# Attention and feed-forward block, then latent-attention and gated-recurrence layers

A Trainium2 kernel in Tile, and a series of changes to it. Each change is traced through the code, then its result is given.

The kernel takes 1024 tokens of width 1024 through an attention and feed-forward block and then a second block of two layers, in five phases that each have their own SBUF pool and PSUM banks. Most matmul operands are fp32 values split into F32R high and low parts; projection weights pass through the `wr`, `wh` and `wl` tags of the persistent `base` pool, and from the second phase on the feature-major activations `h2T` and `xT` live in eight `t2` slots. Intermediates such as `tok`, `sg` and `qm` go through DRAM scratch tiles. Python generators driven by `run` and `interleave` fix the code order of the work. The framework derives dependencies and semaphores from the tile accesses, and a tile waits for a slot of its tag until an earlier owner's accesses are done.

## The inputs

The reference program's inputs, by name, type and shape:

~~~text
x: float32 [1, 1024, 1024]
mem: float32 [1, 256, 1024]
norm_mix: float32 [1, 1024]
w_in: float32 [1, 1024, 6656]
w_gate: float32 [1, 1024, 3072]
b_gate: float32 [1, 3072]
a_q_norm: float32 [1, 64]
a_k_norm: float32 [1, 64]
a_lambda_q1: float32 [1, 64]
a_lambda_k1: float32 [1, 64]
a_lambda_q2: float32 [1, 64]
a_lambda_k2: float32 [1, 64]
a_subln: float32 [1, 128]
b_q_norm: float32 [1, 128]
b_k_norm: float32 [1, 128]
mem_norm: float32 [1, 1024]
w_mem_kv: float32 [1, 1024, 1024]
c_q_norm: float32 [1, 128]
c_k_norm: float32 [1, 128]
w_branch: float32 [1, 3, 512, 1024]
w_out: float32 [1, 1024, 1024]
norm_ffn: float32 [1, 1024]
w_ffn_gate: float32 [1, 1024, 2816]
w_ffn_up: float32 [1, 1024, 2816]
w_ffn_down: float32 [1, 2816, 1024]
mem_2: float32 [1, 256, 1024]
positions_2: int32 [1, 1024]
mla_w_in_2: float32 [1, 1024, 1952]
mla_q_norm_2: float32 [1, 384]
mla_w_uq_2: float32 [1, 384, 1152]
mla_kv_norm_2: float32 [1, 256]
mla_w_ukv_2: float32 [1, 256, 1536]
lru_w_in_2: float32 [1, 1024, 2048]
lru_conv_w_2: float32 [1, 4, 768]
lru_conv_b_2: float32 [1, 768]
lru_w_rgate_2: float32 [1, 12, 64, 64]
lru_b_rgate_2: float32 [1, 768]
lru_w_igate_2: float32 [1, 12, 64, 64]
lru_b_igate_2: float32 [1, 768]
lru_lambda_2: float32 [1, 768]
w_mem_kv_2: float32 [2, 1024, 512]
w_out_2: float32 [2, 1024, 1024]
ln_g_2: float32 [2, 1024]
ln_b_2: float32 [2, 1024]
~~~

## The kernel

This version passes the check below. Parts that the changes do not touch are left out, as marked.

~~~python
import math
from contextlib import contextmanager
from itertools import chain, islice
import concourse.bass as bass
import concourse.tile as tile
from concourse import mybir
from concourse.masks import make_identity
F32 = mybir.dt.float32
F32R = mybir.dt.float32r
F16 = mybir.dt.float16
I32 = mybir.dt.int32
AF = mybir.ActivationFunctionType
ALU = mybir.AluOpType
AX = mybir.AxisListType
PSUM = bass.MemoryType.PSUM
DRAM = bass.MemoryType.DRAM
P = 128
T = 1024
D = 1024
NTB = T // P
DFF = 2816
EPS = 1e-6
ALPHA = 4.0 ** 0.25
LAMBDA_INIT = 0.8 - 0.6 * math.exp(-0.3 * 0)
SLOPES_A = [2.0 ** (-8.0 * i / 4) for i in range(1, 5)]
SLOPES_B = [2.0 ** (-8.0 * i / 12) for i in range(1, 13)]
DILATION = [1, 4, 16]
MASKED = -(2.0 ** 100)
INV_FREQ = [
    float.fromhex(s)
    for s in (
        "0x1.0000000000000p+0", "0x1.1feb340000000p-1", "0x1.43d1360000000p-2", "0x1.6c310e0000000p-3",
        "0x1.99999a0000000p-4", "0x1.ccab860000000p-5", "0x1.030dc40000000p-5", "0x1.235a720000000p-6",
        "0x1.47ae140000000p-7", "0x1.7089380000000p-8", "0x1.9e7c6e0000000p-9", "0x1.d22a500000000p-10",
        "0x1.0624de0000000p-10", "0x1.26d42c0000000p-11", "0x1.4b96be0000000p-12", "0x1.74eea60000000p-13",
    )
]
def two_pi_parts(n, bits):
    from fractions import Fraction
    two_pi = Fraction(6283185307179586476925286766559005768394, 10 ** 39)
    parts = []
    for i in range(n):
        e = math.floor(math.log2(float(two_pi)))
        q = Fraction(2) ** (e - bits + 1)
        v = (two_pi // q) * q if i < n - 1 else Fraction(float(two_pi))
        parts.append(float(v))
        two_pi -= v
    return parts
class Kernel:
    def __init__(self, tc, ins, out):
        self.tc, self.nc, self.I, self.out = tc, tc.nc, ins, out
        self.n = 0
    BASE = {"wr": 2, "wh": 4, "wl": 4, "st1": 10, "st2": 8, "st4": 8, "st8": 4, "st8i": 1, "st12": 2, "lw": 1}
    PHASES = [
        {"pa": 9, "pe": 6, "px": 2, "hl": 2, "nm": 2, "sq": 2, "oa": 1, "bb": 1, "bst": 3, "bcs": 2, "gt": 2, "ev": 3},
        {"pa": 9, "pe": 8, "px": 4, "nm": 2, "sq": 1, "ev": 4},
        {"ct": 10, "u": 4, "hl": 8, "nm": 2, "ev": 2, "rp": 1, "kr": 2},
        {"pb": 8, "e": 2, "u": 4, "hl": 3, "nm": 2, "ev": 2, "av": 1},
        {"pb": 8, "u": 8, "gb": 2, "hl": 2, "nm": 4, "ev": 3, "bns": 2, "av": 1},
    ]
    BANKS = [
        {"mm": 3, "sc": 2, "tr": 2, "pv": 1},
        {"mm": 6, "tr": 2},
        {"mm": 5, "tr": 2, "pv": 1},
        {"mm": 1, "sc": 2, "tr": 2, "pv": 1},
        {"mm": 3, "sc": 1, "tr": 2, "pv": 1},
    ]
    @contextmanager
    def phase(self, i):
        with self.tc.tile_pool(name=f"p{i}", bufs=1) as self.work, self.tc.tile_pool(
            name=f"ps{i}", bufs=1, space=PSUM
        ) as self.psp:
            self.bufs, self.banks = self.PHASES[i], self.BANKS[i]
            yield
    def name(self, s):
        self.n += 1
        return f"{s}{self.n}"
    def sb(self, tag, shape, dtype=F32):
        pool, bufs = (self.base, self.BASE) if tag in self.BASE else (self.work, self.bufs)
        return pool.tile(list(shape), dtype, name=self.name(tag), tag=tag, bufs=bufs[tag])
    def pa(self, shape=(P, 1024), dtype=F32):
        return self.sb("pa", shape, dtype)
    def pb(self, shape=(P, 1024), dtype=F32):
        return self.sb("pb", shape, dtype)
    def pe(self, shape=(P, 1024), dtype=F32):
        return self.sb("pe", shape, dtype)
    def px(self, shape=(P, 1024), dtype=F32):
        return self.sb("px", shape, dtype)
    def hl(self):
        t = self.sb("hl", (P, 2, 512), F32R)
        return t, t[:, 0, :], t[:, 1, :]
    def ev(self, shape=(P, 512), dtype=F32):
        return self.sb("ev", shape, dtype)
    def t2(self, name):
        return self.tp.tile([P, 4, 512], F32R, name=self.name(name), tag="t2", bufs=8)
    def st(self, n):
        return self.sb(f"st{n}", (P, n))
    def ps(self, tag):
        return self.psp.tile([P, 512], F32, name=self.name(tag), tag=tag, bufs=self.banks[tag])
    def ps2(self, tag):
        return self.psp.tile([P, 1024], F32, name=self.name(tag), tag=tag, bufs=self.banks[tag])
    def scratch(self, shape, s="scr"):
        nm = self.name(s)
        return self.dram.tile(list(shape), F32, name=nm, tag=nm)
    def dma(self, out, in_):
        self.nc.sync.dma_start(out=out, in_=in_)
    def split(self, h, l, src, scale=None):
        nc = self.nc
        if scale is None:
            nc.scalar.copy(h, src)
            nc.vector.tensor_sub(l, src, h.bitcast(F32))
        else:
            nc.scalar.activation(out=h, in_=src, func=AF.Copy, scale=scale)
            nc.vector.scalar_tensor_tensor(
                out=l, in0=src, scalar=scale, in1=h.bitcast(F32), op0=ALU.mult, op1=ALU.subtract
            )
    def weights(self, parts, a, b, eng=None):
        n = a * b
        ts = [self.sb(tag, (P, 1024), dt) for tag, dt in (("wr", F32), ("wh", F32R), ("wl", F32R))]
        raw, hi, lo = [t[:, :n].rearrange("p (a b) -> p a b", a=a) for t in ts]
        for dst, src in parts:
            self.dma(dst(raw), src)
        self.nc.scalar.copy(ts[1][:, :n], ts[0][:, :n])
        (eng or self.weight_lo).tensor_tensor(
            out=ts[2][:, :n], in0=ts[0][:, :n], in1=ts[1][:, :n].bitcast(F32), op=ALU.subtract
        )
        return hi, lo
    def slab(self, w, c0, n=128):
        k = w.shape[0] // P
        h, l = self.weights([(lambda t: t, w.rearrange("(k p) m -> p k m", p=P)[:, :, c0:c0 + n])], k, n)
        return [(h[:, i, :], l[:, i, :]) for i in range(k)]
    def pieces(self, w, c0, n, eng=None, order=None):
        k = w.shape[0] // P
        out = {}
        for i in order or range(0, k, 2):
            m = min(2, k - i)
            src = w[i * P:(i + m) * P, c0:c0 + n].rearrange("(k p) m -> p k m", p=P)
            h, l = self.weights([(lambda t: t, src)], m, n, eng)
            out.update({i + j: (h[:, j, :], l[:, j, :]) for j in range(m)})
        return out
    def mm3(self, out, pairs):
        terms = [t for (ah, al), (bh, bl) in pairs for t in ((ah, bh), (ah, bl), (al, bh))]
        self.mmf(out, terms)
    def mmw(self, out, pairs, side, first):
        if not first:
            return self.mm3(out, pairs)
        head, tail = [], []
        for (ah, al), (bh, bl) in pairs:
            head += [(ah, bh), (al, bh) if side else (ah, bl)]
            tail.append((ah, bl) if side else (al, bh))
        self.mmf(out, head + tail)
    def mmf(self, out, pairs, stop=True):
        n = len(pairs)
        for i, (a, b) in enumerate(pairs):
            self.nc.tensor.matmul(out, lhsT=a, rhs=b, start=(i == 0), stop=(stop and i == n - 1))
    def rstd(self, ss, n, d):
        nc = self.nc
        r = self.st(n)
        nc.gpsimd.tensor_scalar(r, ss, 1.0 / d, EPS, op0=ALU.mult, op1=ALU.add)
        nc.gpsimd.tensor_tensor(out=r, in0=r, in1=self.neghalf.to_broadcast([P, n]), op=ALU.pow)
        return r
    def row_rstd(self, x, d):
        ss = self.st(2)
        for i in range(2):
            junk = self.sb("sq", (P, 512))
            self.nc.scalar.activation(
                out=junk[:, :d // 2], in_=x[:, i * d // 2:(i + 1) * d // 2], func=AF.Square, accum_out=ss[:, i:i + 1]
            )
        s1 = self.st(1)
        self.nc.gpsimd.tensor_tensor(out=s1, in0=ss[:, 0:1], in1=ss[:, 1:2], op=ALU.add)
        return self.rstd(s1, 1, d)
    def transpose4(self, srcs, rows=P):
        ps = self.ps("tr")
        for j, s in enumerate(srcs):
            self.nc.tensor.transpose(ps[:rows, j * P:(j + 1) * P], s, self.ident)
        return ps
    def to_fm(self, src, dst, tb):
        for half in range(2):
            ps = self.transpose4([src[:, (half * 4 + j) * P:(half * 4 + j + 1) * P] for j in range(4)])
            v = ps.rearrange("p (c t) -> p c t", c=4)
            h, l = dst(half, tb)
            self.split(h, l, v)
    def constants(self):
        nc, c, I = self.nc, self.cst, self.I
        self.ident = c.tile([P, P], F32, name="ident")
        make_identity(nc, self.ident)
        self.neghalf = c.tile([P, 1], F32, name="neghalf")
        nc.gpsimd.memset(self.neghalf, -0.5)
        self.base_e = c.tile([P, 1], F32, name="base_e")
        nc.gpsimd.memset(self.base_e, math.e)
        self.ident_r = c.tile([P, P], F32R, name="ident_r")
        nc.vector.tensor_copy(self.ident_r, self.ident)
        m = self.ev((P, P))
        nc.gpsimd.memset(m, 0.0)
        nc.gpsimd.affine_select(
            out=m, in_=m, pattern=[[-1, P]], compare_op=ALU.is_ge, fill=MASKED, base=0, channel_multiplier=1
        )
        self.mask_r = c.tile([P, P], F32R, name="mask_r")
        nc.vector.tensor_copy(self.mask_r, m)
    def small_constants(self):
        nc, c, I = self.nc, self.cst, self.I
        lv = self.ev((P, 4, 64))
        for i, k in enumerate(("a_lambda_q1", "a_lambda_k1", "a_lambda_q2", "a_lambda_k2")):
            self.dma(lv[:, i, :], I[k][0:1, :].to_broadcast([P, 64]))
        prod = self.ev((P, 2, 64))
        for i in range(2):
            nc.vector.tensor_tensor(out=prod[:, i], in0=lv[:, 2 * i], in1=lv[:, 2 * i + 1], op=ALU.mult)
# ... lines 208 to 211 left out
        self.neglam = c.tile([P, 1], F32, name="neglam")
        nc.vector.tensor_sub(self.neglam, ex[:, 1:2], ex[:, 0:1])
        nc.vector.tensor_scalar(self.neglam, self.neglam, LAMBDA_INIT, None, op0=ALU.subtract)
        g = c.tile([P, 6], F32, name="gains")
# ... lines 216 to 220 left out
        self.gk = c.tile([P, 3], F32, name="gk")
# ... lines 222 to 226 left out
        self.g_sub = c.tile([P, 1], F32, name="g_sub")
        self.dma(self.g_sub, I["a_subln"].rearrange("o d -> d o"))
        nc.vector.tensor_scalar(self.g_sub, self.g_sub, 1.0 - LAMBDA_INIT, None, op0=ALU.mult)
        self.hb_gate = c.tile([P, 24], F32, name="hb_gate")
        self.dma(self.hb_gate, I["b_gate"].rearrange("o (c p) -> p (o c)", p=P))
        nc.vector.tensor_scalar(self.hb_gate, self.hb_gate, 0.5, None, op0=ALU.mult)
        self.gains_mla = c.tile([P, 5], F32, name="gains_mla")
        self.dma(self.gains_mla[:, 0:3], I["mla_q_norm_2"].rearrange("o (c p) -> p (o c)", p=P))
        self.dma(self.gains_mla[:, 3:5], I["mla_kv_norm_2"].rearrange("o (c p) -> p (o c)", p=P))
    def rope_tables(self):
        nc, c = self.nc, self.cst
        self.cos = c.tile([P, NTB, 16], F32, name="cos")
        self.sin2 = c.tile([P, NTB, 2, 16], F32, name="sin2")
# ... lines 240 to 242 left out
        nc.vector.tensor_copy(pf, pi_)
        ang = self.ev((P, NTB, 16))
        for j in range(16):
            nc.vector.tensor_scalar(ang[:, :, j], pf, INV_FREQ[j], None, op0=ALU.mult)
        k = self.ev((P, NTB, 16))
        magic = 1.5 * 2.0 ** 23
        nc.vector.tensor_scalar(k, ang, 1.0 / (2.0 * math.pi), magic, op0=ALU.mult, op1=ALU.add)
# ... lines 250 to 309 left out
    def mem_kv_2(self):
        I = self.I
# ... lines 312 to 335 left out
    def make_hT(self):
        nc, I = self.nc, self.I
        self.hT = [self.tp.tile([P, 4, T], F32R, name=self.name("hT"), tag="t4", bufs=4) for _ in range(4)]
# ... lines 339 to 352 left out
    def hT_lhs(self, k, tb, g):
        out = []
        for t in (self.hT[k // 4], self.hT[2 + k // 4]):
            t = t[:, k % 4, :]
            if g == 0:
                out.append(t[:, tb * P:(tb + 1) * P])
            elif g == 1:
                r, j = tb // 2, tb % 2
                out.append(t.rearrange("p (i r) -> p r i", r=4)[:, r, j * P:(j + 1) * P])
            else:
                out.append(t.rearrange("p (i r) -> p r i", r=8)[:, tb, :])
        return tuple(out)
    def hT_rhs(self, k, th):
        return tuple(t[:, k % 4, th * 512:(th + 1) * 512] for t in (self.hT[k // 4], self.hT[2 + k // 4]))
    def in_proj(self, c0, g, evac, w=None):
        w = w or self.pieces(self.I["w_in"][0], c0, 512)
        for tb in range(NTB):
            ps = self.ps("mm")
            self.mmw(ps, [(self.hT_lhs(k, tb, g), w[k]) for k in range(8)], 1, tb == 0)
            evac(tb, ps)
    def gates(self):
        nc, I = self.nc, self.I
        self.gate_s = [[self.scratch([P, 512], "gate") for _ in range(2)] for _ in range(24)]
        for c in range(24):
            w = self.slab(I["w_gate"][0], c * P)
            for th in range(2):
                ps = self.ps("mm")
                self.mmw(ps, [(w[k], self.hT_rhs(k, th)) for k in range(8)], 0, th == 0)
                t = self.sb("gt", (P, 512))
                nc.scalar.activation(out=t, in_=ps, func=AF.Tanh, scale=0.5, bias=self.hb_gate[:, c:c + 1])
                self.dma(self.gate_s[c][th], t)
            yield
    def evac_qk(self, dst, nh, hd, scale):
        def f(tb, ps):
            n = self.head_norm(ps, nh, hd)
            tp = self.transpose4([n[:, j * P:(j + 1) * P] for j in range(4)])
            t, h, l = self.hl()
            self.split(h, l, tp, scale=scale)
            for i in range(2):
                self.dma(
                    dst[:, i, :, tb * P:(tb + 1) * P].rearrange("h p t -> p h t"),
                    t[:, i, :].bitcast(F32).rearrange("p (h t) -> p h t", h=4),
                )
        return f
    def evac_v(self, dst):
        def f(tb, ps):
            t = self.ev()
            self.nc.vector.tensor_copy(t, ps)
            self.dma(dst[tb * P:(tb + 1) * P, :], t)
        return f
    def proj_a(self, w0):
        self.aq = self.scratch([4, 2, P, T], "aq")
        self.ak = self.scratch([4, 2, P, T], "ak")
        self.av = self.scratch([T, 512], "av")
        self.in_proj(0, 0, self.evac_qk(self.aq, 8, 64, None), w0)
        self.in_proj(512, 0, self.evac_qk(self.ak, 8, 64, self.gk[:, 0:1]))
        self.in_proj(1024, 0, self.evac_v(self.av))
# ... lines 410 to 491 left out
    def store_out(self, branch, chunk, th, src, scale):
        t, h, l = self.hl()
        self.split(h, l, src, scale=scale)
        self.dma(self.outT[branch][th][:, :, chunk, :], t.bitcast(F32))
    def proj_c(self):
        self.cq = self.scratch([4, 2, P, T], "cq")
        self.in_proj(6144, 0, self.evac_qk(self.cq, 4, 128, None))
# ... lines 499 to 551 left out
            def f(tb, ps):
                n = self.head_norm(ps, 4, 128)
                tp = self.transpose4([n[:, j * P:(j + 1) * P] for j in range(4)])
                t = self.ev()
                if scale is None:
                    self.nc.scalar.copy(t, tp)
                else:
                    self.nc.scalar.activation(out=t, in_=tp, func=AF.Copy, scale=scale)
                self.dma(
                    dst[:, :, tb * P:(tb + 1) * P].rearrange("h p t -> p h t"), t.rearrange("p (h t) -> p h t", h=4)
                )
# ... lines 563 to 588 left out
    def token_rows(self, ap, g, th):
        if g == 0:
            return ap[th * 512:(th + 1) * 512, :].rearrange("(t p) c -> p t c", p=P)
        if g == 1:
            return ap.rearrange("(j p r) c -> p r j c", p=P, r=4)[:, 2 * th:2 * th + 2]
        return ap.rearrange("(p r) c -> p r c", r=8)[:, 4 * th:4 * th + 4]
# ... lines 595 to 683 left out
    def combine_b(self):
        nc = self.nc
        for tb in range(NTB):
# ... lines 687 to 699 left out
            w = self.sb("st12", (P, 3, 4))
            nc.vector.tensor_tensor(out=w, in0=nm, in1=mn.unsqueeze(1).to_broadcast([P, 3, 4]), op=ALU.subtract)
            nc.scalar.activation(out=w, in_=w, func=AF.Exp, scale=-1.0)
            wl = self.sb("st12", (P, 3, 4))
# ... lines 704 to 710 left out
            for g in range(3):
                eng = nc.gpsimd if g == 2 else nc.vector
                eng.tensor_tensor(
                    out=v4(og[g]), in0=v4(og[g]), in1=w[:, g].unsqueeze(2).to_broadcast([P, 4, P]), op=ALU.mult
                )
            nc.vector.tensor_tensor(out=og[0], in0=og[0], in1=og[1], op=ALU.add)
            nc.vector.tensor_tensor(out=og[0], in0=og[0], in1=og[2], op=ALU.add)
            tp = self.transpose4([og[0][:, j * P:(j + 1) * P] for j in range(4)])
            t, h, lo = self.hl()
            self.split(h, lo, tp)
            th, c = tb // 4, slice(tb % 4 * P, (tb % 4 + 1) * P)
            for i in range(2):
                self.dma(
                    self.outT[1][th][:, i, :, c], t[:, i, :].bitcast(F32).rearrange("p (h t) -> p h t", h=4)
                )
            yield
    def merge_and_out(self):
        nc, I = self.nc, self.I
        gain = self.pa()
        self.dma(gain, I["norm_ffn"][0:1, :].to_broadcast([P, D]))
        self.h2T, self.x1 = [], []
        for th in range(2):
            ops = []
# ... lines 734 to 746 left out
            for oc in range(8):
                acc = None
                for b in range(3):
                    w = self.slab(I["w_branch"][0, b], oc * P)
                    ps = self.ps("mm")
                    self.mm3(ps, [(w[k], ops[b](k)) for k in range(4)])
                    g = self.ev()
                    self.dma(g, self.gate_s[b * 8 + oc][th])
                    nc.vector.scalar_tensor_tensor(out=g, in0=g, scalar=1.0, in1=ps, op0=ALU.add, op1=ALU.mult)
                    if acc is None:
                        acc = self.sb("nm", (P, 512))
                        first = g
                    elif b == 1:
# ... lines 760 to 763 left out
            lhs = lambda k, t: (mh[k // 2][:, k % 2, t * P:(t + 1) * P], mh[4 + k // 2][:, k % 2, t * P:(t + 1) * P])
            x1 = [self.pe() for _ in range(4)]
            for t in range(4):
                self.dma(x1[t], I["x"][0, (th * 4 + t) * P:(th * 4 + t + 1) * P, :])
            hT = [self.t2("h2T") for _ in range(4)]
            for ch in range(2):
                w = self.pieces(I["w_out"][0], ch * 512, 512)
                for t in range(4):
                    ps = self.ps("mm")
                    self.mmw(ps, [(lhs(k, t), w[k]) for k in range(8)], 1, t == 0)
                    xc = x1[t][:, ch * 512:(ch + 1) * 512]
                    nc.vector.tensor_tensor(out=xc, in0=xc, in1=ps, op=ALU.add)
                    if ch == 1:
                        r = self.row_rstd(x1[t], D)
                        xs = self.px()
                        nc.vector.scalar_tensor_tensor(out=xs, in0=x1[t], scalar=r, in1=gain, op0=ALU.mult, op1=ALU.mult)
                        c = slice(t * P, (t + 1) * P)
                        self.to_fm(xs, lambda half, tb: (hT[half][:, :, c], hT[2 + half][:, :, c]), t)
            self.h2T.append(hT)
            self.x1 += x1
    def fm_rhs(self, x, k, th):
        t = x[th]
        return t[k // 4][:, k % 4, :], t[2 + k // 4][:, k % 4, :]
    def fm_lhs(self, x, k, tb):
        c = slice(tb % 4 * P, (tb % 4 + 1) * P)
        t = x[tb // 4]
        return t[k // 4][:, k % 4, c], t[2 + k // 4][:, k % 4, c]
    def ffn(self):
        nc, I = self.nc, self.I
        groups = [(0, 4), (4, 4), (8, 4), (12, 4), (16, 3), (19, 3)]
        self.xres = [self.scratch([P, D], "xres") for _ in range(NTB)]
        for gi, (c0, n) in enumerate(groups):
            acts = []
            for c in range(c0, c0 + n):
                wg = self.slab(I["w_ffn_gate"][0], c * P)
                wu = self.slab(I["w_ffn_up"][0], c * P)
                ah, al = self.pa(dtype=F32R), self.pa(dtype=F32R)
                for th in range(2):
                    pg, pu = self.ps("mm"), self.ps("mm")
                    self.mmw(pg, [(wg[k], self.fm_rhs(self.h2T, k, th)) for k in range(8)], 0, th == 0)
                    s = self.ev()
                    nc.scalar.activation(out=s, in_=pg, func=AF.Silu)
                    self.mmw(pu, [(wu[k], self.fm_rhs(self.h2T, k, th)) for k in range(8)], 0, th == 0)
# ... lines 807 to 811 left out
            if last:
                self.xT = [[self.t2("xT") for _ in range(4)] for _ in range(2)]
            for ch in range(2):
                w = self.pieces(I["w_ffn_down"][0, c0 * P:(c0 + n) * P], ch * 512, 512)
                for tb in range(NTB):
                    ps = self.ps("mm")
                    c = slice(tb * P, (tb + 1) * P)
                    self.mmw(ps, [((acts[k][0][:, c], acts[k][1][:, c]), w[k]) for k in range(n)], 1, tb == 0)
                    xc = self.x1[tb][:, ch * 512:(ch + 1) * 512]
                    nc.vector.tensor_tensor(out=xc, in0=xc, in1=ps, op=ALU.add)
                    if last and ch == 1:
                        self.finish_x(self.x1[tb], tb)
    def finish_x(self, x, tb):
        self.dma(self.xres[tb], x)
        hT, c = self.xT[tb // 4], slice(tb % 4 * P, (tb % 4 + 1) * P)
        self.to_fm(x, lambda half, _: (hT[half][:, :, c], hT[2 + half][:, :, c]), tb)
    def fm_proj(self, w, c0, evac, ths=(0, 1)):
        s = self.slab(w, c0)
        for th in ths:
            ps = self.ps("mm")
            self.mmw(ps, [(s[k], self.fm_rhs(self.xT, k, th)) for k in range(8)], 0, th == ths[0])
            evac(th, ps)
            yield
    def gate_2(self, w, c0, cs=range(8), ths=(0, 1)):
        nc = self.nc
        for c in cs:
            def f(th, ps, c=c):
                t = self.ev()
                nc.scalar.activation(out=t, in_=ps, func=AF.Tanh, scale=0.5)
                nc.vector.scalar_tensor_tensor(out=t, in0=t, scalar=1.0, in1=ps, op0=ALU.add, op1=ALU.mult)
                self.dma(self.sg[c][th], t)
            yield from self.fm_proj(w, c0 + c * P, f, ths)
    def q_mem_2(self, w, c0, ths=(0, 1)):
        for c in range(2):
            def f(th, ps, c=c):
                t, h, l = self.hl()
                self.split(h, l, ps)
                self.dma(
                    self.qm[:, c * P:(c + 1) * P, th * 512:(th + 1) * 512].rearrange("i p t -> p i t"), t.bitcast(F32)
                )
            yield from self.fm_proj(w, c0 + c * P, f, ths)
    def stacked_pv(self, es, v, kcs, dst):
        nc = self.nc
        pv = self.ps("pv")
        for i, (kc, t0) in enumerate(kcs):
            tp = self.ps("tr")
            for t in range(t0, 4):
                nc.tensor.transpose(tp[:, t * P:(t + 1) * P], es[t][:, kc * P:(kc + 1) * P], self.ident)
            _, ph, pl = self.hl()
            c = slice(t0 * P, 512)
            self.split(ph[:, c], pl[:, c], tp[:, c])
            nc.tensor.matmul(pv[:, c], lhsT=v[:, kc, :], rhs=ph[:, c], start=(i == 0), stop=False)
            nc.tensor.matmul(pv[:, c], lhsT=v[:, kc, :], rhs=pl[:, c], start=False, stop=(i == len(kcs) - 1))
        o = self.sb("av", (P, 512))
        nc.scalar.copy(o[0:64], pv[64:128])
        nc.vector.tensor_tensor(out=o[0:64], in0=o[0:64], in1=pv[0:64], op=ALU.add)
        self.dma(dst, o[0:64])
    def mem_attn_2(self, layer, th):
        nc = self.nc
        for hd in range(4):
            page, v = self.pb(dtype=F32R), self.sb("nm", (P, 2, P), F32R)
            q, k1, k2 = page[:, 0:512], page[:, 512:768], page[:, 768:1024]
            rows = slice(hd * 64, hd * 64 + 64)
            for i in range(2):
                half, other = slice(i * 64, i * 64 + 64), slice(64 - i * 64, 128 - i * 64)
                self.dma(q[half].bitcast(F32), self.qm[i, rows, th * 512:(th + 1) * 512])
                self.dma(k1[half].bitcast(F32), self.mk[layer][i, rows, :])
                self.dma(k2[other].bitcast(F32), self.mk[layer][i, rows, :])
            self.dma(
                v.bitcast(F32), self.mv[layer][:, hd].rearrange("(k p) i e -> p k (i e)", p=P)
            )
            ps = self.ps2("sc")
            for t in range(4):
                c = slice(t * P, (t + 1) * P)
                self.mmf(ps[:, t * 256:(t + 1) * 256], [(q[:, c], k1), (q[:, c], k2)])
            e = self.sb("u", (P, 4, 256))
            self.softmax_rows([ps], e, 64 ** -0.5)
            self.stacked_pv(
                [e[:, t, :] for t in range(4)], v, [(0, 0), (1, 0)],
                self.tok[6 + hd // 2][th][hd % 2 * 64:hd % 2 * 64 + 64, :],
            )
            yield
    Y_ORDER = (6, 7, 0, 1, 2, 3, 4, 5)
    def mix_y(self, tok, sg, th, pages=None):
        nc = self.nc
        if pages:
            t = [self.sb(pages, (P, 2, 512), F32R) for _ in range(8)]
            y = [(t[c // 2][:, c % 2, :], t[4 + c // 2][:, c % 2, :]) for c in range(8)]
        else:
            t = [self.t2("y") for _ in range(4)]
            y = [(t[c // 4][:, c % 4, :], t[2 + c // 4][:, c % 4, :]) for c in range(8)]
        for c in self.Y_ORDER:
            a, b = self.ev(), self.sb("nm", (P, 512))
            self.dma(a, tok[c][th])
            self.dma(b, sg[c][th])
            nc.vector.tensor_tensor(out=a, in0=a, in1=b, op=ALU.mult)
            self.split(*y[c], a, scale=0.5)
        return y
    def ln_gains(self, layer):
        self.gb = [self.sb("gb", (P, D)) for _ in range(2)]
        for t, k in zip(self.gb, ("ln_g_2", "ln_b_2")):
            self.dma(t, self.I[k][layer:layer + 1, :].to_broadcast([P, D]))
    def mix_u(self, xres, th):
        u = [self.sb("u", (P, D)) for _ in range(4)]
        for t in range(4):
            self.dma(u[t], xres[th * 4 + t])
        return u
    def mix_w(self, layer, ch):
        return self.pieces(self.I["w_out_2"][layer], ch * 512, 512, self.nc.vector, (6, 0, 2, 4))
    def mix_out(self, w, y, u, th, ch, first, final):
        nc = self.nc
        if ch == 1 and not final:
            self.xT[th] = [self.t2("xT") for _ in range(4)]
        for t in range(4):
            tb = th * 4 + t
            ps = self.ps("mm")
            c = slice(t * P, (t + 1) * P)
            self.mmw(ps, [((y[k][0][:, c], y[k][1][:, c]), w[k]) for k in self.Y_ORDER], 1, first and t == 0)
            uc = u[t][:, ch * 512:(ch + 1) * 512]
            nc.vector.scalar_tensor_tensor(out=uc, in0=uc, scalar=ALPHA, in1=ps, op0=ALU.mult, op1=ALU.add)
            if ch == 1:
                self.layer_norm(u[t])
                if final:
                    self.dma(self.out[0, tb * P:(tb + 1) * P, :], u[t])
                else:
                    self.finish_x(u[t], tb)
            yield
    def layer_norm(self, u):
        nc = self.nc
        bs = self.sb("bns", (P, 2, nc.vector.BN_STATS_DIM))
        for i in range(2):
            nc.vector.bn_stats(out=bs[:, i, :], in_=u[:, i * 512:(i + 1) * 512])
        mv = self.st(2)
        nc.vector.bn_aggr(out=mv, in_=bs)
        r = self.rstd(mv[:, 1:2], 1, 1.0)
        nc.vector.tensor_scalar(u, u, mv[:, 0:1], r, op0=ALU.subtract, op1=ALU.mult)
        nc.vector.tensor_tensor(out=u, in0=u, in1=self.gb[0], op=ALU.mult)
        nc.gpsimd.tensor_tensor(out=u, in0=u, in1=self.gb[1], op=ALU.add)
    def rope(self, out, x, tb, nh):
        nc = self.nc
        halves = lambda t: t.rearrange("p h (a b) -> p h a b", a=2)
        cos = self.cos[:, tb].unsqueeze(1).unsqueeze(1).to_broadcast([P, nh, 2, 16])
        tmp = self.sb("rp", (P, nh, 32))
        for i in range(2):
            nc.vector.tensor_tensor(
                out=tmp[:, :, i * 16:i * 16 + 16], in0=x[:, :, 16 - i * 16:32 - i * 16],
                in1=self.sin2[:, tb, i].unsqueeze(1).to_broadcast([P, nh, 16]), op=ALU.mult,
            )
        nc.vector.tensor_tensor(out=halves(out), in0=halves(x), in1=cos, op=ALU.mult)
        nc.vector.tensor_tensor(out=out, in0=out, in1=tmp, op=ALU.add)
    def mla_in(self):
# ... lines 963 to 965 left out
        cT = [tuple(self.sb("ct", (P, T), F32R) for _ in range(2)) for _ in range(5)]
        for part, (c0, n, nch, g0) in enumerate(((0, 384, 3, 0), (384, 288, 2, 3))):
            w = self.pieces(w_in, c0, n)
            d = nch * P
            for th in range(2):
                cs = []
                if part == 1:
                    kps = self.ps("pv")
                for t in range(4):
                    tb = th * 4 + t
                    ps = self.ps("mm")
                    self.mmw(ps[:, :n], [(self.fm_lhs(self.xT, k, tb), w[k]) for k in range(8)], 1, tb == 0)
                    sq = self.sb("nm", (P, 512))
                    ss = self.st(1)
                    nc.scalar.activation(out=sq[:, :d], in_=ps[:, :d], func=AF.Square, accum_out=ss)
# ... lines 981 to 983 left out
                    nc.vector.tensor_scalar(cp[:, t % 2, :d], ps[:, :d], r, None, op0=ALU.mult)
                    cs.append(cp[:, t % 2, :])
                    if part == 1:
                        kr = self.sb("kr", (P, 1, 32))
# ... lines 988 to 1059 left out
    def mla_attn(self, th):
        nc = self.nc
        nk = 512 * (th + 1)
        for hd in range(12):
# ... lines 1064 to 1067 left out
            else:
                k = [self.pb(dtype=F32R)[0:96] for _ in range(2)]
            v = self.pb((P, nk // P, P), F32R)
            self.dma(
                q.bitcast(F32), self.qT[:, hd * 96:(hd + 1) * 96, th * 512:(th + 1) * 512].rearrange("i p t -> p i t")
# ... lines 1073 to 1080 left out
            for t in range(4):
# ... lines 1082 to 1087 left out
                else:
                    if t % 2 == 0:
                        ep = self.sb("u", (P, 2, 512))
                    e = ep[:, t % 2, :]
                if th == 1 or t % 2 == 0:
                    ps = self.ps2("sc")
                off = 0 if th == 1 else t % 2 * 512
# ... lines 1095 to 1099 left out
                nc.tensor.matmul(
                    ps[:, off + n - P:off + n], lhsT=self.ident_r, rhs=self.mask_r, start=False, stop=True
                )
                m, l = self.st(1), self.st(1)
                nc.vector.tensor_reduce(out=m, in_=ps[:, off:off + n], axis=AX.X, op=ALU.max, negate=True)
                nc.scalar.activation(out=e[:, :n], in_=ps[:, off:off + n], func=AF.Exp, bias=m, accum_out=l)
                r = self.st(1)
# ... lines 1107 to 1115 left out
            )
            yield
    def lru_constants(self):
        nc, I, c = self.nc, self.I, self.cst
        v6 = lambda ap: ap.rearrange("o (c p) -> p (o c)", p=P)
        self.cw = c.tile([P, 4, 6], F32, name="conv_w")
        for t in range(4):
            self.dma(self.cw[:, t, :], v6(I["lru_conv_w_2"][0, t:t + 1, :]))
        lc = c.tile([P, 6, 6], F32, name="lru_c")
# ... lines 1125 to 1148 left out
        self.u_tail = c.tile([P, 6, 3], F32, name="u_tail")
        nc.vector.memset(self.u_tail, 0.0)
        self.h_tail = c.tile([P, 6], F32, name="h_tail")
# ... lines 1152 to 1162 left out
    def lru(self, th):
        nc = self.nc
        w_in = self.I["lru_w_in_2"][0]
        state = []
        for c in range(6):
            col = slice(c, c + 1)
            page, page2 = self.pb(), self.pb()
            xc, dd, tau, ti, u = page[:, :512], page[:, 512:], page2[:, :512], page2[:, 512:], page2[:, 0:515]
            gw = self.sb("nm", (P, 4, P), F32R)
            self.dma(gw.bitcast(F32), self.gw[:, c])
            nc.gpsimd.tensor_copy(u[:, 0:3], self.u_tail[:, c, :])
            def f(th, ps):
                nc.scalar.copy(u[:, 3:515], ps)
                nc.scalar.activation(out=xc, in_=ps, func=AF.Identity, scale=self.cw[:, 3, col], bias=self.conv_b[:, col])
            yield from self.fm_proj(w_in, c * P, f, (th,))
            nc.gpsimd.tensor_copy(self.u_tail[:, c, :], u[:, 512:515])
            for tap in range(3):
                nc.vector.scalar_tensor_tensor(
                    out=xc, in0=u[:, tap:tap + 512], scalar=self.cw[:, tap, col], in1=xc, op0=ALU.mult, op1=ALU.add
                )
            _, xh, xl = self.hl()
            self.split(xh, xl, xc)
            ps2 = self.ps2("sc")
            for g in range(2):
                ps = ps2[:, g * 512:g * 512 + 512]
                self.mm3(ps, [((gw[:, 2 * g, :], gw[:, 2 * g + 1, :]), (xh, xl))])
                if g == 0:
                    t = self.ev()
                    nc.scalar.activation(out=t, in_=ps, func=AF.Tanh, scale=0.5, bias=self.hbr[:, col])
                    nc.scalar.activation(out=tau, in_=t, func=AF.Tanh, scale=self.sp2[:, col], bias=self.sp2[:, col])
                    nc.scalar.activation(out=dd, in_=t, func=AF.Exp, scale=self.nsp4[:, col], bias=self.nsp4[:, col])
                else:
                    nc.scalar.activation(out=ti, in_=ps, func=AF.Tanh, scale=0.5, bias=self.hbi[:, col])
            nc.vector.tensor_scalar(dd, dd, 0.5, 0.5, op0=ALU.mult, op1=ALU.add)
            t = self.ev()
            nc.vector.scalar_tensor_tensor(out=t, in0=tau, scalar=1.0, in1=dd, op0=ALU.add, op1=ALU.mult)
            nc.vector.scalar_tensor_tensor(out=t, in0=t, scalar=2.0, in1=dd, op0=ALU.subtract, op1=ALU.mult)
            nc.vector.scalar_tensor_tensor(out=xc, in0=ti, scalar=1.0, in1=xc, op0=ALU.add, op1=ALU.mult)
            nc.gpsimd.tensor_tensor(out=xc, in0=xc, in1=t, op=ALU.mult)
            nc.vector.tensor_scalar(dd, t, -2.0, -1.0, op0=ALU.mult, op1=ALU.add)
            state.append((c, xc, dd, tau, ti))
            if c % 3 == 2:
                for _, _, _, tau, _ in state:
                    nc.scalar.activation(out=tau, in_=tau, func=AF.Sqrt)
                for c2, xc, dd, tau, hs in state:
                    nc.gpsimd.tensor_tensor(out=xc, in0=xc, in1=tau, op=ALU.mult)
                    nc.vector.tensor_tensor_scan(
                        out=hs, data0=dd, data1=xc, initial=self.h_tail[:, c2:c2 + 1], op0=ALU.mult, op1=ALU.subtract
                    )
                    nc.gpsimd.tensor_copy(self.h_tail[:, c2:c2 + 1], hs[:, 511:512])
                    self.dma(self.tok[c2][th], hs)
                state = []
            yield
    def run(self):
        tc, nc = self.tc, self.nc
        pool = lambda name, **k: tc.tile_pool(name=name, bufs=1, **k)
        with pool("dram", space=DRAM) as self.dram, pool("cst") as self.cst, pool("base") as self.base:
            self.outT = [[self.scratch([P, 2, 4, 512], "outT") for _ in range(2)] for _ in range(3)]
            self.bqkv, self.b_out = {}, {}
            with pool("t4") as self.tp, self.phase(0):
                self.weight_lo = nc.gpsimd
                self.constants()
                w0 = self.make_hT()
                self.small_constants()
                self.proj_a(w0)
                self.proj_c()
                self.mem_kv()
                self.mem_kv_2()
                projs = chain(*(self.proj_b(g) for g in range(3)))
                self.interleave((self.attn_a(), 8), (projs, 9))
                rest = chain(self.attn_c(), *(self.attn_b(g) for g in range(3)), self.combine_b())
                self.interleave((rest, 40), (self.gates(), 24))
            with pool("t2") as self.tp:
                with self.phase(1):
                    self.weight_lo = nc.vector
                    self.merge_and_out()
                    self.ffn()
                self.weight_lo = nc.gpsimd
                self.block_2()
    def interleave(self, *streams):
        live = [[g, n, 0] for g, n in streams]
        while live:
            s = min(live, key=lambda s: s[2] / s[1])
            s[2] += 1
            if next(s[0], self) is self:
                live.remove(s)
    def block_2(self):
        I = self.I
        w0, w1 = I["mla_w_in_2"][0], I["lru_w_in_2"][0]
        halves = lambda n: [[self.scratch([P, 512], n) for _ in range(2)] for _ in range(8)]
        tok0, sg0 = self.tok, self.sg = halves("tok"), halves("sg")
        x0 = self.xres
        run = lambda *g: [None for _ in chain(*g)]
        with self.phase(2):
            self.rope_tables()
            self.lru_constants()
            cT = self.mla_in()
            self.mla_qkv(cT)
        with self.phase(3):
            self.qm = self.scratch([2, 256, T], "qm")
            run(self.q_mem_2(w0, 1696))
            run(self.mla_attn(0), self.mem_attn_2(0, 0), self.mem_attn_2(0, 1), self.mla_attn(1))
            run(self.gate_2(w0, 672))
            y0 = self.mix_y(tok0, sg0, 0)
        with self.phase(4):
            x1 = self.xres = [self.scratch([P, D], "xres") for _ in range(NTB)]
            self.ln_gains(0)
            y1 = self.mix_y(tok0, sg0, 1, "pb")
            for th, y in enumerate((y0, y1)):
                u = self.mix_u(x0, th)
                for ch in range(2):
                    w = self.mix_w(0, ch)
                    run(self.mix_out(w, y, u, th, ch, True, False))
            self.qm = self.scratch([2, 256, T], "qm")
            tok1, sg1 = self.tok, self.sg = halves("tok"), halves("sg")
            gate = self.gate_2(w1, 768, (6, 7, 0, 1, 2, 3))
            run(self.q_mem_2(w1, 1792, (0,)))
            self.interleave((self.lru(0), 12), (islice(gate, 6), 6), (self.mem_attn_2(1, 0), 4))
            run(self.q_mem_2(w1, 1792, (1,)))
            self.interleave((self.lru(1), 12), (gate, 6), (self.mem_attn_2(1, 1), 4))
            self.ln_gains(1)
            run(self.gate_2(w1, 768, (4, 5), (0,)))
            run(self.gate_2(w1, 768, (4, 5), (1,)))
            y0 = self.mix_y(tok1, sg1, 0)
            y1 = self.mix_y(tok1, sg1, 1)
            u0, u1 = self.mix_u(x1, 0), self.mix_u(x1, 1)
            for ch in range(2):
                w = self.mix_w(1, ch)
                run(self.mix_out(w, y0, u0, 0, ch, True, True), self.mix_out(w, y1, u1, 1, ch, False, True))
_INS = [
    "x", "mem", "norm_mix", "w_in", "w_gate", "b_gate", "a_q_norm", "a_k_norm", "a_lambda_q1", "a_lambda_k1",
    "a_lambda_q2", "a_lambda_k2", "a_subln", "b_q_norm", "b_k_norm", "mem_norm", "w_mem_kv", "c_q_norm",
    "c_k_norm", "w_branch", "w_out", "norm_ffn", "w_ffn_gate", "w_ffn_up", "w_ffn_down", "mem_2", "positions_2",
    "mla_w_in_2", "mla_q_norm_2", "mla_w_uq_2", "mla_kv_norm_2", "mla_w_ukv_2", "lru_w_in_2", "lru_conv_w_2",
    "lru_conv_b_2", "lru_w_rgate_2", "lru_b_rgate_2", "lru_w_igate_2", "lru_b_igate_2", "lru_lambda_2",
    "w_mem_kv_2", "w_out_2", "ln_g_2", "ln_b_2",
]
def kernel(**inputs):
    import numpy as np
    import concourse.bacc as bacc
    from concourse.bass_utils import run_bass_kernel_spmd
    nc = bacc.Bacc("TRN2", target_bir_lowering=False, num_devices=1)
    arrays, aps = {}, {}
    for name in _INS:
        a = np.ascontiguousarray(inputs[name])
        arrays["in_" + name] = a
        aps[name] = nc.dram_tensor("in_" + name, a.shape, mybir.dt.from_np(a.dtype), kind="ExternalInput").ap()
    out = nc.dram_tensor("out_0", (1, T, D), F32, kind="ExternalOutput").ap()
    with tile.TileContext(nc, schedule_with_timeline_sim=True) as tc:
        Kernel(tc, aps, out).run()
    r = run_bass_kernel_spmd(nc, [arrays], core_ids=[0])
    return r.results[0]["out_0"]
~~~

## The check

Each version is built for the chip and then run in the instruction-level simulator with its race detector on. The run must end, and the outputs must be finite and agree with the reference within bounds. A version can fail by a data race (a PSUM bank conflict among them), a semaphore race, a deadlock, NaN or inf, wrong values, a read of memory that it has not written, or a refusal by the build. The simulator fills memory that was never written with NaN and refuses most reads of bytes that still belong to an earlier tile. Tile gives a tile its slot at its first write; tiles of one tag take their slots in the order in which the code first writes them, while other ready work may be reordered; a deadlock over slots is found when the kernel is built.

## Change 1, to the kernel above

~~~diff
--- before.py
+++ after.py
@@ -832,9 +832,9 @@
             self.mmw(ps, [(s[k], self.fm_rhs(self.xT, k, th)) for k in range(8)], 0, th == ths[0])
             evac(th, ps)
             yield
-    def gate_2(self, w, c0, cs=range(8), ths=(0, 1)):
-        nc = self.nc
-        for c in cs:
+    def gate_2(self, w, c0, ths=(0, 1)):
+        nc = self.nc
+        for c in range(8):
             def f(th, ps, c=c):
                 t = self.ev()
                 nc.scalar.activation(out=t, in_=ps, func=AF.Tanh, scale=0.5)
@@ -1275,20 +1275,21 @@
                     run(self.mix_out(w, y, u, th, ch, True, False))
             self.qm = self.scratch([2, 256, T], "qm")
             tok1, sg1 = self.tok, self.sg = halves("tok"), halves("sg")
-            gate = self.gate_2(w1, 768, (6, 7, 0, 1, 2, 3))
+            gate = self.gate_2(w1, 768)
             run(self.q_mem_2(w1, 1792, (0,)))
-            self.interleave((self.lru(0), 12), (islice(gate, 6), 6), (self.mem_attn_2(1, 0), 4))
+            self.interleave((self.lru(0), 12), (islice(gate, 10), 10), (self.mem_attn_2(1, 0), 4))
             run(self.q_mem_2(w1, 1792, (1,)))
-            self.interleave((self.lru(1), 12), (gate, 6), (self.mem_attn_2(1, 1), 4))
+            lru = self.lru(1)
+            self.interleave((islice(lru, 6), 6), (gate, 6), (self.mem_attn_2(1, 1), 4))
             self.ln_gains(1)
-            run(self.gate_2(w1, 768, (4, 5), (0,)))
-            run(self.gate_2(w1, 768, (4, 5), (1,)))
             y0 = self.mix_y(tok1, sg1, 0)
+            u0, u1 = self.mix_u(x1, 0), self.mix_u(x1, 1)
+            w = self.mix_w(1, 0)
+            self.interleave((lru, 6), (self.mix_out(w, y0, u0, 0, 0, True, True), 4))
             y1 = self.mix_y(tok1, sg1, 1)
-            u0, u1 = self.mix_u(x1, 0), self.mix_u(x1, 1)
-            for ch in range(2):
-                w = self.mix_w(1, ch)
-                run(self.mix_out(w, y0, u0, 0, ch, True, True), self.mix_out(w, y1, u1, 1, ch, False, True))
+            run(self.mix_out(w, y1, u1, 1, 0, False, True))
+            w = self.mix_w(1, 1)
+            run(self.mix_out(w, y0, u0, 0, 1, True, True), self.mix_out(w, y1, u1, 1, 1, False, True))
 _INS = [
     "x", "mem", "norm_mix", "w_in", "w_gate", "b_gate", "a_q_norm", "a_k_norm", "a_lambda_q1", "a_lambda_k1",
     "a_lambda_q2", "a_lambda_k2", "a_subln", "b_q_norm", "b_k_norm", "mem_norm", "w_mem_kv", "c_q_norm",
~~~

`gate_2` now visits all eight chunks in order, ten steps run beside `lru(0)` and six beside the first half of `lru(1)`, and the second half of `lru(1)` is interleaved with the first `mix_out`. Two things are to be checked: whether every read of `xT[0]` precedes the reuse of its `t2` slots by `y0`, and whether `lru`'s slabs can obtain `wh` and `wl` slots while `w` is live.

The `t2` tag has eight slots, four for `xT[0]` and four for `xT[1]`. `xT[0]` is read by `fm_proj` with `th` 0, in `q_mem_2(w1, 1792, (0,))`, `lru(0)` and `gate_2`. `islice(gate, 10)` and then `(gate, 6)` issue all 16 gate steps before `mix_y(tok1, sg1, 0)`, and of `xT`, `lru(1)` reads only `xT[1]`. So every read of `xT[0]` stands before the four tiles of `y0`, and that place holds.

`mix_w(1, 0)` calls `weights` four times, which fills the four `wh` and four `wl` slots. They stay held until the matmuls of all four `t` in this `mix_out`, and those of the later `mix_out` on `y1` with the same `w`, have read them. Both streams start at ratio 0 and `lru` is listed first, so chunk 3's slab and its `ps("mm")` precede every `mm` tile of `mix_out`.

Chunk 3 loads its raw slab, but its `wh` tile needs one of the four held slots. Those wait for `mix_out`'s matmuls, whose `mm` tiles come after chunk 3's `mm` tile in that tag's order. The first write of chunk 3's `mm` tile is a matmul that reads the missing `wh`. The circle is closed.

Verdict: it deadlocks.

Result: the version deadlocked.

~~~text
DeadlockException: Deadlock detected!
Tile wh5134_25579 (needed by I-25582, InstTensorCopy from kernel.py::123) is waiting for a slot of tag 'wh' of pool 'base' (bufs=4); all of that tag's slots are held by wh5119_25550, wh5122_25556, wh5125_25562, wh5128_25568.
Tile wr5158_25784 (needed by I-25787, InstDMACopy from kernel.py::106) is waiting for a slot of tag 'wr' of pool 'base' (bufs=2); all of that tag's slots are held by wr5133_25578, wr5146_25694.
Tile nm5174_25896 (needed by I-25898, InstDMACopy from kernel.py::106) is waiting for a slot of tag 'nm' of pool 'p4' (bufs=4); all of that tag's slots are held by nm5132_25575, nm5145_25691, nm5157_25781, nm5172_25889.
If the tiles on a line above must be live at the same time, raise bufs= for their tag or give some of them another tag.
[cut]
~~~

## Change 2, to the kernel above

~~~diff
--- before.py
+++ after.py
@@ -121,7 +121,7 @@
         for dst, src in parts:
             self.dma(dst(raw), src)
         self.nc.scalar.copy(ts[1][:, :n], ts[0][:, :n])
-        (eng or self.weight_lo).tensor_tensor(
+        self.weight_lo.tensor_tensor(
             out=ts[2][:, :n], in0=ts[0][:, :n], in1=ts[1][:, :n].bitcast(F32), op=ALU.subtract
         )
         return hi, lo
~~~

`weights` now always computes the low part on `self.weight_lo`, so the `nc.vector` that `mix_w` passes as `eng` is no longer used. Two things are to be checked: whether all operands of that subtraction lie in memory that the engine in `weight_lo` can access, and whether its order among `layer_norm`'s GpSimd operations lets every `wl` slot be released.

The three tiles come from `for tag, dt in (("wr", F32), ("wh", F32R), ("wl", F32R))`. All three tags are in `BASE`, so `sb` takes them from `self.base`, opened as `pool("base")` without a `space`, which means SBUF. `run` sets `self.weight_lo = nc.gpsimd` before `self.block_2()`. The Trainium skill's page "PSUM — Partial Sum Buffer" bars GpSimd from PSUM, and no operand lies there. The slabs of `lru`, which pass no `eng`, issue this same subtraction on GpSimd.

Each `mix_w` writes four `wl` tiles into four slots. The earlier owners are read by matmuls that precede it in the code: each `mix_out` is exhausted by `run` before the next `self.mix_w(0, ch)` or `self.mix_w(1, ch)`. The matmuls of `mix_out` rotate through three `mm` banks, each freed by the VectorE `scalar_tensor_tensor` into `uc`.

The GpSimd work of `layer_norm` is the two operations of `rstd` and the addition of `self.gb[1]`. It needs statistics, `u` and gains produced earlier, never a later `wl`. Every wait therefore points back in the code, so taking the code in order always advances and each `wl` slot is released.

Verdict: it passes the check.

Result: the version passed the check.

## Change 3, to the kernel above

~~~diff
--- before.py
+++ after.py
@@ -1201,7 +1201,7 @@
             nc.gpsimd.tensor_tensor(out=xc, in0=xc, in1=t, op=ALU.mult)
             nc.vector.tensor_scalar(dd, t, -2.0, -1.0, op0=ALU.mult, op1=ALU.add)
             state.append((c, xc, dd, tau, ti))
-            if c % 3 == 2:
+            if c == 5:
                 for _, _, _, tau, _ in state:
                     nc.scalar.activation(out=tau, in_=tau, func=AF.Sqrt)
                 for c2, xc, dd, tau, hs in state:
~~~

The square roots, scans and stores of `lru` now run once, after all six chunks, where they ran after every third chunk. Two things are to be checked: whether the `pb` slots suffice for all pages that `state` keeps live until the scans, and whether each scan still reads and updates its own `h_tail` column in the order of `th`.

Each chunk takes two `pb` pages, so six chunks name 12 pages for eight slots, and `mem_attn_2` adds one page per head. The Python list `state` holds no slot; a slot is held until the last instruction on its tile. For chunk 0 the last instructions are the `Sqrt` on `tau`, the multiply into `xc`, the scan into `hs`, the copy to `h_tail` and the store to `self.tok[c2][th]`.

These read chunk 0's two pages and its `h_tail` column, write into those pages, `h_tail` and a DRAM scratch with its own tag, and claim no new slot. Nothing in them depends on a later chunk. When a later page finds `pb` full, this tail is ready and may be moved ahead of the blocked work. A page of `mem_attn_2` is finished by code that precedes the next step. No circle forms.

The scan uses `initial=self.h_tail[:, c2:c2 + 1]` with `c2` stored in `state`, and `c == 5` is reached once per call with six entries. `lru(0)` is exhausted before the body of `lru(1)` starts, so the tracked dependency puts each column's copy for `th` 0 before its scan for `th` 1.

Verdict: it passes the check.

Result: the version passed the check.

## Change 4, to the kernel above

~~~diff
--- before.py
+++ after.py
@@ -840,7 +840,8 @@
                 nc.scalar.activation(out=t, in_=ps, func=AF.Tanh, scale=0.5)
                 nc.vector.scalar_tensor_tensor(out=t, in0=t, scalar=1.0, in1=ps, op0=ALU.add, op1=ALU.mult)
                 self.dma(self.sg[c][th], t)
-            yield from self.fm_proj(w, c0 + c * P, f, ths)
+            self.fm_proj(w, c0 + c * P, f, ths)
+            yield
     def q_mem_2(self, w, c0, ths=(0, 1)):
         for c in range(2):
             def f(th, ps, c=c):
~~~

In `gate_2`, `yield from self.fm_proj(...)` becomes a call to `self.fm_proj(...)` followed by one `yield` per chunk. Two things are to be checked: whether the steps that `gate_2` yields still cover all its chunks under `islice(gate, 6)` and `interleave`, and whether every `self.sg[c][th]` is written before `mix_y` loads it.

`fm_proj` contains `yield`, so calling it only builds a generator; none of its body runs. `gate_2` drops that generator and yields once per chunk, six times for `(6, 7, 0, 1, 2, 3)`. `islice(gate, 6)` takes all six steps beside `lru(0)`. Beside `lru(1)`, the first `next(s[0], self)` on `gate` returns `self` and the stream is removed. The control flow ends, but no step issues a slab, a matmul or an evacuation.

The store `self.dma(self.sg[c][th], t)` stands in `f`, which runs only where `fm_proj` reaches `evac(th, ps)`. In phase 3, `run(self.gate_2(w0, 672))` makes eight empty steps. `y0 = self.mix_y(tok0, sg0, 0)` follows, `Y_ORDER` begins with 6, and `self.dma(b, sg[c][th])` loads `sg0[6][0]`.

That `[P, 512]` DRAM scratch has its own tag and was never filled, so the simulator's NaN covers all of it. `sg1` in phase 4 is empty in the same way, but its loads come later in the code. On a chip the load would bring in whatever that memory held, and `y0` would be wrong there as well.

Verdict: it produces NaN or inf.

Result: the version produced NaN or inf.

~~~text
NonfiniteError: sg3241_16919 has 65536 nan elements, 100%
~~~

## Change 5, to the kernel above

~~~diff
--- before.py
+++ after.py
@@ -849,7 +849,8 @@
                 self.dma(
                     self.qm[:, c * P:(c + 1) * P, th * 512:(th + 1) * 512].rearrange("i p t -> p i t"), t.bitcast(F32)
                 )
-            yield from self.fm_proj(w, c0 + c * P, f, ths)
+            self.fm_proj(w, c0 + c * P, f, ths)
+            yield
     def stacked_pv(self, es, v, kcs, dst):
         nc = self.nc
         pv = self.ps("pv")
~~~

In `q_mem_2`, `yield from self.fm_proj(...)` becomes a call to `self.fm_proj(...)` followed by one `yield` per chunk. Two things are to be checked: whether every part of `self.qm` that `mem_attn_2` loads has been written by then, and whether exhausting `q_mem_2` through `run` still issues the work of both chunks for each `th` in `ths`.

`self.qm` is a `[2, 256, T]` DRAM scratch with a tag of its own, made at the start of phase 3. Its store, `self.qm[:, c * P:(c + 1) * P, th * 512:(th + 1) * 512]`, stands in the `f` of `q_mem_2`, and `f` runs only when the body of `fm_proj` reaches `evac(th, ps)`. `fm_proj` contains `yield`, so the plain call builds a generator that is thrown away with its body unstarted.

`run(self.q_mem_2(w0, 1696))` still ends: `for c in range(2)` gives two steps. In each one `f` is defined, the call returns at once and the bare `yield` follows. No slab is loaded, no matmul is issued and no `hl` tile is stored, for either chunk or either `th`.

The next `run` reaches `mem_attn_2(0, 0)`. Its first head, with `i` 0, executes `self.dma(q[half].bitcast(F32), self.qm[i, rows, th * 512:(th + 1) * 512])` and reads 64 rows of 512 columns that were never written. The simulator holds NaN there; a chip would load stale HBM into the queries. The second `qm`, in phase 4, has the same fault and is read later.

Verdict: it produces NaN or inf.

Result: the version produced NaN or inf.

~~~text
NonfiniteError: qm3611_18802 has 32768 nan elements, 100%
~~~

## Change 6, to the kernel above

~~~diff
--- before.py
+++ after.py
@@ -56,7 +56,7 @@
         {"pa": 9, "pe": 8, "px": 4, "nm": 2, "sq": 1, "ev": 4},
         {"ct": 10, "u": 4, "hl": 8, "nm": 2, "ev": 2, "rp": 1, "kr": 2},
         {"pb": 8, "e": 2, "u": 4, "hl": 3, "nm": 2, "ev": 2, "av": 1},
-        {"pb": 8, "u": 8, "gb": 2, "hl": 2, "nm": 4, "ev": 3, "bns": 2, "av": 1},
+        {"pb": 7, "u": 8, "gb": 2, "hl": 2, "nm": 4, "ev": 3, "bns": 2, "av": 1},
     ]
     BANKS = [
         {"mm": 3, "sc": 2, "tr": 2, "pv": 1},
~~~

The number of `pb` buffers in the last phase goes from eight to seven. Two things are to be checked: whether the pages that `lru` holds in `state`, together with the `page` of the interleaved `mem_attn_2`, fit in the `pb` slots, and whether the tiles that `mix_y` takes with `"pb"` for `y1` can all obtain slots before `mix_out` reads them.

Each chunk of `lru` takes two pages, and `if c % 3 == 2` runs the scans after three chunks, so its pages reach six. `mem_attn_2` takes one page per head and issues all of that page's readers before its `yield`. In code order at most 6 + 1 = 7 pages are live, which seven slots hold.

`mix_y(tok0, sg0, 1, "pb")` takes eight tiles, with the high part of chunk `c` in `t[c // 2]` and the low part in `t[4 + c // 2]`. `Y_ORDER` starts 6, 7, 0, 1, 2, 3, 4, so the first writes go to `t[3]`, `t[7]`, `t[0]`, `t[4]`, `t[1]`, `t[5]`, `t[2]` and eighth to `t[6]`, by the `scalar_tensor_tensor` of `split`.

Seven tiles fill the tag and `t[6]` waits. Every one of the seven is read by `mix_out` for `th` 1 in both `ch` 0 and `ch` 1, so none is released before the groups of `ch` 1 are done. Already the first group of `ch` 0 reads `y[4][1]`, which is `t[6]`, and cannot be completed. `t[6]` waits for readers that wait for `t[6]`, and no order of the other work frees a slot.

Verdict: it deadlocks.

Result: the version deadlocked.

~~~text
DeadlockException: Deadlock detected!
Tile gb5107_25548 (needed by I-25550, InstDMACopy from kernel.py::106) is waiting for a slot of tag 'gb' of pool 'p4' (bufs=2); all of that tag's slots are held by gb4630_22911, gb4631_22912.
Tile pb4638_22921 (needed by I-22971, InstTensorScalarPtr from kernel.py::114) is waiting for a slot of tag 'pb' of pool 'p4' (bufs=7); all of that tag's slots are held by pb4632_22915, pb4633_22916, pb4634_22917, pb4635_22918, pb4636_22919, pb4637_22920, pb4639_22922.
Tile nm4876_24130 (needed by I-24131, InstDMACopy from kernel.py::106) is waiting for a slot of tag 'nm' of pool 'p4' (bufs=4); all of that tag's slots are held by nm4821_23828, nm4832_23900, nm4850_23982, nm4862_24074.
[cut]
~~~
